# A change to a kernel

A Trainium2 kernel in Tile. Each change is traced through the code before it is run; then its result is given, and at the end why.

## The inputs

From the reference program:

~~~python
D_MODEL = 1024
BATCH = 1
SEQ = 512
DEPTH = 2
DEC_BATCH = 8
DEC_SEQ = 4
PAST_LEN = 2048
PAGE_SIZE = 128
HEAD_DIM = 64
SB_HEADS = 4
SB_WIDTH = SB_HEADS * HEAD_DIM
FOX_HEADS = 4
FOX_WIDTH = FOX_HEADS * HEAD_DIM
SSM_HEADS = 8
SSM_HEAD_DIM = 64
SSM_INNER = SSM_HEADS * SSM_HEAD_DIM
SSM_GROUPS = 2
SSM_STATE = 128
SSM_CONV = 4
SSM_CONV_DIM = SSM_INNER + 2 * SSM_GROUPS * SSM_STATE
SSM_CHUNK = 128
Q_BLOCK = 128
N_BRANCH = 3
FFN_HIDDEN = 4 * D_MODEL
RMS_EPS = 1e-6
NEG_INF = -1e30
DT_MIN = 0.001
DT_MAX = 0.1
SPLIT_SIZES = (SB_WIDTH, SB_WIDTH, SB_WIDTH, FOX_WIDTH, FOX_WIDTH, FOX_WIDTH, FOX_HEADS,
               SSM_INNER, SSM_CONV_DIM, SSM_HEADS, N_BRANCH * D_MODEL)
IN_WIDTH = sum(SPLIT_SIZES)
kernel_name = 'hybrid_stickbreak_ssd_fox_step'
~~~

The reference program's inputs, by name, type and shape:

~~~text
x_prompt: float32 [1, 512, 1024]
x_sample: float32 [8, 4, 1024]
cache_sb_k: float32 [2, 160, 128, 4, 64]
cache_sb_v: float32 [2, 160, 128, 4, 64]
cache_fox_k: float32 [2, 160, 128, 4, 64]
cache_fox_v: float32 [2, 160, 128, 4, 64]
cache_fox_logf: float32 [2, 160, 128, 4]
state_ssm: float32 [2, 8, 8, 64, 128]
state_conv: float32 [2, 8, 3, 1024]
page_table: int32 [8, 16]
norm1_g: float32 [2, 1024]
w_in: float32 [2, 1024, 6156]
b_forget: float32 [2, 4]
conv_w: float32 [2, 4, 1024]
conv_b: float32 [2, 1024]
dt_bias: float32 [2, 8]
a_log: float32 [2, 8]
d_skip: float32 [2, 8]
ssm_norm_g: float32 [2, 512]
w_sb_out: float32 [2, 256, 1024]
w_ssm_out: float32 [2, 512, 1024]
w_fox_out: float32 [2, 256, 1024]
w_o: float32 [2, 1024, 1024]
norm2_g: float32 [2, 1024]
w_up: float32 [2, 1024, 4096]
w_down: float32 [2, 4096, 1024]
final_norm_g: float32 [1024]
~~~

## The kernel

This version passes the check below. Parts that the changes do not touch are left out, as marked.

~~~python
from contextlib import ExitStack
import numpy as np
import concourse.bass as bass
import concourse.tile as tile
from concourse import mybir
F32 = mybir.dt.float32
F32R = mybir.dt.float32r
I32 = mybir.dt.int32
AF = mybir.ActivationFunctionType
OP = mybir.AluOpType
AX = mybir.AxisListType
PSUM = bass.MemoryType.PSUM
DRAM = bass.MemoryType.DRAM
P = 128
D = 1024
KD = D // P
DEPTH = 2
NP = 512
NB = 8
NQ = 4
NS = NB * NQ
T = NP + NS
TH = T // 2
PAST = 2048
PAGE = 128
NPG = PAST // PAGE
HD = 64
HALF = 4 * T
NEG = -1e30
EPS = 1e-6
COL_SB = 0
COL_FX = 768
COL_F = 1536
COL_Z = 1540
COL_XBC = 2052
COL_DT = 3076
COL_GATE = 3084
SLAB_SB, SLAB_FX, SLAB_SMALL, SLAB_Z, SLAB_XBC, SLAB_GATE = 0, 6, 12, 13, 17, 25
LR = NP + 3 + 7 * NB
LA = LR - 3
FFN = 4096
def _constants():
    cols, parts, at = {}, [], 0
    def add(name, a):
        nonlocal at
        b = np.zeros((P, a.shape[1]), np.float32)
        b[:a.shape[0]] = a
        cols[name] = (at, at + a.shape[1])
        parts.append(b)
        at += a.shape[1]
# ... lines 51 to 54 left out
    same = b[:, None] == b[None, :]
# ... lines 56 to 60 left out
    own = rb[:, None] == tb[None, :]
    sb = own & (tq[None, :] < q[:, None])
    fx = own & (tq[None, :] <= q[:, None])
    add("sb01", sb)
    add("sbneg", np.where(sb, 0.0, NEG))
    add("fxneg", np.where(fx, 0.0, NEG))
    add("pick", own & (tq[None, :] == q[:, None]))
    add("qsel", (r[:, None] // 32) == np.arange(4)[None, :])
# ... lines 69 to 71 left out
    sm = (tb[:, None] == tb[None, :]) & (t[:, None] <= t[None, :])
    four = lambda m: np.tile(m, (4, 1))
# ... lines 74 to 83 left out
    add("rep", np.tile(np.eye(P).reshape(P, 4, 1, 32), (1, 1, 4, 1)).reshape(P, 512))
    add("ltri", same & (pg[:, None] < pg[None, :]))
    add("selh", np.arange(4)[:, None] == h[None, :])
    return np.ascontiguousarray(np.concatenate(parts, 1)), cols
def _slabs(w, kb, n):
    depth, rows, columns = w.shape
    w = w.reshape(depth, rows // (kb * P), kb, P, columns // n, n)
    return np.ascontiguousarray(w.transpose(0, 1, 4, 3, 2, 5).reshape(depth, -1, P, kb * n))
PCOL, _at = {}, 0
for _name, _n in (("norm1_g", 8), ("norm2_g", 8), ("conv_w", 32), ("conv_b", 8), ("ssm_norm_g", 4), ("final_norm_g", 8)):
# ... lines 94 to 96 left out
NPC = _at
def _params(inputs):
    g = {n: np.asarray(inputs[n]) for n in ("norm1_g", "norm2_g", "conv_w", "conv_b", "ssm_norm_g", "final_norm_g")}
    pc = np.concatenate([g[n].reshape(-1, P) for n in g]).T
    skip = np.asarray(inputs["d_skip"]).reshape(DEPTH, 4, 2)[:, :, np.arange(P) // 64].transpose(2, 0, 1)
    fb = np.zeros((P, DEPTH, 2), np.float32)
    fb[0:4, :, 0] = np.asarray(inputs["b_forget"]).T
    fb[32:40, :, 0] = np.asarray(inputs["dt_bias"]).T
    fb[32:40, :, 1] = np.asarray(inputs["a_log"]).T
    return np.ascontiguousarray(np.concatenate([pc, skip.reshape(P, -1), fb.reshape(P, -1)], 1))
def _layout(inputs):
    w = np.asarray(inputs["w_in"])
    cols = np.concatenate([np.arange(COL_SB, COL_F), np.arange(COL_F, COL_F + 32), np.arange(COL_DT, COL_DT + 96),
                           np.arange(COL_Z, COL_XBC), np.arange(COL_XBC, COL_DT), np.arange(COL_GATE, w.shape[2])])
    out = {"w_in": _slabs(w[:, :, cols], KD, P)}
    for name, kb, n in (("w_o", KD, P), ("w_up", KD, P), ("w_down", 4, 2 * P), ("w_ssm_out", 4, 2 * P),
                        ("w_sb_out", 2, 4 * P), ("w_fox_out", 2, 4 * P)):
        out[name] = _slabs(np.asarray(inputs[name]), kb, n)
    x = np.concatenate([np.asarray(inputs["x_prompt"]).reshape(NP, D), np.asarray(inputs["x_sample"]).reshape(NS, D)])
    out["x"] = np.ascontiguousarray(x.reshape(2, TH, 2, 4, P).transpose(0, 2, 4, 3, 1))
    h0 = np.asarray(inputs["state_ssm"])
    out["state_ssm"] = np.ascontiguousarray(h0.reshape(DEPTH, 4, 2, 512, P).transpose(0, 1, 4, 2, 3))
    c0 = np.asarray(inputs["state_conv"])
    out["state_conv"] = np.ascontiguousarray(c0.reshape(DEPTH, 24, 8, P).transpose(0, 3, 2, 1))
    out["params"] = _params(inputs)
    for name in ("cache_sb_k", "cache_fox_k"):
        k = np.asarray(inputs[name])
        k = k.reshape(*k.shape[:4], 2, 32)
        out[name] = np.ascontiguousarray(k.transpose(0, 1, 5, 3, 4, 2).reshape(-1, 1024))
    pt = np.asarray(inputs["page_table"])
    p = np.arange(P) // 32
    keys = pt.reshape(2, 4, NPG)[:, p].transpose(1, 2, 0).reshape(P, 2 * NPG)
    values = pt.reshape(NB, 4, 4)[:, :, p].transpose(2, 1, 0).reshape(P, 4 * NB)
    out["page_table"] = np.ascontiguousarray(np.concatenate([keys, values, pt.reshape(P, 1)], 1))
    return out
def _restore(o):
    r = {n: o[n] for n in o if n[:2] in ("p_", "s_")}
    y = o["y"].transpose(0, 4, 1, 3, 2).reshape(T, D)
    r["y_prompt"], r["y_sample"] = y[:NP].reshape(1, NP, D), y[NP:].reshape(NB, NQ, D)
    for n in ("sb_k", "fox_k"):
        k = o[n].transpose(0, 3, 2, 1).reshape(DEPTH, T, 4, HD)
        r["p_" + n], r["s_" + n] = k[:, None, :NP], k[:, NP:].reshape(DEPTH, NB, NQ, 4, HD)
    r["p_ssm"] = o["p_state"].transpose(0, 2, 1).reshape(DEPTH, 1, 8, HD, P)
    r["s_ssm"] = o["s_state"].transpose(0, 1, 3, 4, 2).reshape(DEPTH, NB, 8, HD, P)
    c = o["conv"].transpose(0, 3, 2, 1).reshape(DEPTH, 27, D)
    r["p_conv"], r["s_conv"] = c[:, None, :3], c[:, 3:].reshape(DEPTH, NB, 3, D)
    return tuple(np.ascontiguousarray(r[n]) for n in _RETURNED)
def _trunk(ctx, tc, i, o, cc):
    nc = tc.nc
    act, dve, pool = nc.scalar, nc.vector, nc.gpsimd
    NPOOL = i["cache_sb_v"].shape[1]
    cst = ctx.enter_context(tc.tile_pool(name="cst", bufs=1))
    wp = ctx.enter_context(tc.tile_pool(name="wp", bufs=2))
    hp = ctx.enter_context(tc.tile_pool(name="hp", bufs=11))
    kvp = ctx.enter_context(tc.tile_pool(name="kvp", bufs=9))
    tr = ctx.enter_context(tc.tile_pool(name="tr", bufs=4))
    sm = ctx.enter_context(tc.tile_pool(name="sm", bufs=2))
    ps = ctx.enter_context(tc.tile_pool(name="ps", bufs=1, space=PSUM))
    dr = ctx.enter_context(tc.tile_pool(name="dr", bufs=2, space=DRAM))
    def half(dtype=F32):
        return hp.tile([P, HALF], dtype, tag="half", name="half")
    def blocks(t, n=4):
        return t[:, :n * T].rearrange("p (k t) -> p k t", t=T)
    class Feat:
        def __init__(self, n=KD, dtype=F32, now=True):
            self.n = n
            self.tiles = [blocks(half(dtype)) for _ in range(n // 4 if now else 0)]
        def at(self, k, t0, t1):
            return self.tiles[k // 4][:, k % 4, t0:t1]
    class View:
        def __init__(self, ap):
            self.ap, self.n = ap, ap.shape[1]
        def at(self, k, t0, t1):
            return self.ap[:, k, t0:t1]
    def kv(dtype=F32):
        return kvp.tile([P, 1024], dtype, tag="kv", name="kv")
    def trt():
        return tr.tile([P, 512], F32, tag="tr", name="tr")
    def tst():
        return tr.tile([P, 512], F32, tag="ts", name="ts", bufs=4)
    def gt():
        return tr.tile([P, TH], F32, tag="gt", name="gt", bufs=4)
    def rawt():
        return tr.tile([P, LR], F32, tag="raw", name="raw", bufs=5)
    BANKS = {"g": 2, "z": 2, "t": 1, "o": 1, "s": 1, "a": 1}
    def bank(tag):
        return ps.tile([P, 512], F32, tag=tag, name=tag, bufs=BANKS[tag])
    pe = {"t": 0.0}
    def mm(out, w, x, **kw):
        n = float(np.prod(x.shape[1:]))
        pe["t"] += n * (1 if x.dtype == F32R else 4) * out.shape[0] / P / 2400
        nc.tensor.matmul(out, w, x, **kw)
    def turned(out, x, one):
        pe["t"] += 0.1
        nc.tensor.transpose(out, x, one)
    def weave(*streams):
        live = [dict(g=g, n=n, a=a, b=b, done=0, at=0.0, cond=None) for g, n, a, b in streams]
        while live:
            held = [e for e in live if e["cond"] is None or e["cond"]()]
            ready = [e for e in held if e["at"] <= pe["t"]]
            if not ready:
                pe["t"] = min(e["at"] for e in held)
                continue
            s_ = min(ready, key=lambda e: e["a"] + (e["b"] - e["a"]) * e["done"] / e["n"])
            s_["done"] += 1
            try:
                r = next(s_["g"])
                s_["cond"] = r if callable(r) else None
                s_["at"] = 0.0 if callable(r) else pe["t"] + 0.3 * (r or 0.0)
            except StopIteration:
                live.remove(s_)
    def after(res, key):
        yield lambda: key in res
    def run(g):
        for _ in g:
            pass
    def some(g, n):
        for _ in range(n):
            yield next(g)
    def chain(*gs):
        for g in gs:
            yield from g
    act.preload_act_table_set("natural_log_exp_and_others")
    C = cst.tile([P, cc["reset"][0]], F32, name="C")
# ... lines 221 to 224 left out
    PC = cst.tile([P, NPC + 6 * DEPTH], F32, name="PC")
# ... lines 226 to 228 left out
    nc.gpsimd.dma_start(C[:, :P], i["consts"][:, :P])
    def cv(name, rows=P):
        a, b = cc[name]
        return C[:rows, a:b]
    ident, ones = cv("ident"), cv("ones")
    epsb = cst.tile([P, 1], F32, name="epsb")
    dve.memset(epsb, EPS)
    DSK = PC[:, NPC:NPC + 4 * DEPTH].rearrange("p (l k) -> p l k", l=DEPTH)
    FB = PC[:64, NPC + 4 * DEPTH:].rearrange("p (l n) -> p l n", l=DEPTH)
    sgnb = cst.tile([64, DEPTH], F32, name="sgnb")
    mulc = cst.tile([64, DEPTH], F32, name="mulc")
    idx = [cst.tile([P, 65], I32, name=f"idx{l}") for l in range(DEPTH)]
    def pc(name, l, k):
        c = PCOL[name, l] + k
        return PC[:, c:c + 1]
    def parameters():
        nc.sync.dma_start(C[:, 2 * P:], i["consts"][:, 2 * P:cc["reset"][0]])
        ptl = tr.tile([P, 65], I32, tag="ts", name="ptl", bufs=4)
        setup = trt()
        nc.gpsimd.dma_start(ptl, i["page_table"])
        pages = setup[:, 16:16 + 65]
        dve.tensor_copy(pages, ptl)
        for l in range(DEPTH):
            f = setup[:, 96 + 65 * l:96 + 65 * (l + 1)]
            dve.tensor_scalar(f[:, :64], pages[:, :64], float(l * NPOOL), 32.0, op0=OP.add, op1=OP.mult)
            dve.tensor_scalar(f[:, :64], f[:, :64], cv("rowbase"), None, op0=OP.add)
            dve.tensor_scalar(f[:, 64:], pages[:, 64:], float(l * NPOOL), None, op0=OP.add)
            dve.tensor_copy(idx[l], f)
        for l in range(DEPTH):
            dve.tensor_tensor(sgnb[:, l:l + 1], FB[:, l, 0:1], cv("fsgn", 64), op=OP.mult)
            act.activation(mulc[:, l:l + 1], FB[:, l, 1:2], AF.Exp)
            dve.tensor_scalar(mulc[:, l:l + 1], mulc[:, l:l + 1], -1.0, None, op0=OP.mult)
    krows = {c: i[c] for c in ("cache_sb_k", "cache_fox_k")}
    vrows = {c: i[c].rearrange("l n (s q) h d -> (l n s) (q h d)", q=4) for c in ("cache_sb_v", "cache_fox_v")}
    lrows = i["cache_fox_logf"].rearrange("l n s h -> (l n) (s h)")
    def gather(dst, rows, index):
        nc.gpsimd.indirect_dma_start(dst, None, rows, bass.IndirectOffsetOnAxis(ap=index, axis=0))
    def halves():
        return ((0, 0, TH), (1, TH, T))
    def split(hi, lo, src):
        act.copy(hi, src)
        dve.tensor_tensor(lo, src, hi.bitcast(F32), op=OP.subtract)
    def wsplit(raw, kb, n, keep=False):
        if keep:
            hi, lo = [kv(F32R).rearrange("p (k c) -> p k c", k=kb) for _ in range(2)]
        else:
            hi = wp.tile([P, kb, n], F32R, tag="wh", name="wh")
            lo = wp.tile([P, kb, n], F32R, tag="wl", name="wl")
        act.copy(hi, raw)
        dve.tensor_tensor(lo, raw, hi.bitcast(F32), op=OP.subtract)
        return hi, lo
    def wslab(src, kb, n, keep=False):
        raw = wp.tile([P, kb, n], F32, tag="wr", name="wr", bufs=2)
        nc.sync.dma_start(raw, src.rearrange("p (k c) -> p k c", k=kb))
        return wsplit(raw, kb, n, keep)
    turn = {"n": 0, "tags": ("g",)}
    def unit(w, c0, x, s):
        hi, lo = w
        kb = hi.shape[1]
        t0, t1 = s * TH, (s + 1) * TH
        turn["n"] += 1
        acc = bank(turn["tags"][turn["n"] % len(turn["tags"])])[:, :TH]
        for k in range(kb):
            wh = hi[:, k, c0:c0 + P]
            mm(acc, wh, x[0].at(k, t0, t1), start=k == 0, stop=False)
            mm(acc, wh, x[1].at(k, t0, t1), start=False, stop=False)
        for k in range(kb):
            mm(acc, lo[:, k, c0:c0 + P], x[0].at(k, t0, t1), start=False, stop=k == kb - 1)
        return acc
    def soft(u, src):
        act.activation(u, src, AF.Abs)
        act.activation(u, u, AF.Exp, scale=-1.0)
        act.activation(u, u, AF.Ln, bias=1.0)
    def sigmoid(out, src):
        soft(out, src)
        dve.scalar_tensor_tensor(out, src, 0.0, out, op0=OP.min, op1=OP.subtract)
        act.activation(out, out, AF.Exp)
    def softplus(out, src):
        soft(out, src)
        dve.scalar_tensor_tensor(out, src, 0.0, out, op0=OP.max, op1=OP.add)
    def rsqrt(acc, scale):
        rb = gt()
        act.activation(rb, acc, AF.Ln, scale=scale, bias=epsb)
        act.activation(rb, rb, AF.Exp, scale=-0.5)
        return rb
    def rstd(ssq, scale, n, tag="g"):
        acc = bank(tag)[:, :n]
        mm(acc, ones, ssq)
        return rsqrt(acc, scale)
    def sumsq(ssq, x, k, s):
        src = x.at(k, s * TH, (s + 1) * TH)
        if k == 0:
            act.activation(ssq, src, AF.Square)
        else:
            q = tst()[:, :TH]
            act.activation(q, src, AF.Square)
            dve.tensor_tensor(ssq, ssq, q, op=OP.add)
    def scaled(h, x, gname, l, rb, s):
        t0, t1 = s * TH, (s + 1) * TH
        for k in range(KD):
            u = gt()
            dve.scalar_tensor_tensor(u, x.at(k, t0, t1), pc(gname, l, k), rb, op0=OP.mult, op1=OP.mult)
            split(h[0].at(k, t0, t1), h[1].at(k, t0, t1), u)
    def norm(h, x, gname, l, ssqs, s):
        scaled(h, x, gname, l, rstd(ssqs[s], 1.0 / D, TH, "t"), s)
    def ssq_tiles():
        t = sm.tile([P, T], F32, tag="ssq", name="ssq", bufs=1)
        return t[:, :TH], t[:, TH:], t
    h = Feat(dtype=F32R), Feat(dtype=F32R)
    idle = trt()
    dve.memset(idle, 0.0)
    warm = bank("a")
    for _ in range(5):
# ... lines 342 to 349 left out
    def qkv(res, l, col, h, ko, vo, vT, head):
# ... lines 351 to 353 left out
        vn = tr.tile([P, 5, 256], F32, tag="vn", name="vn", bufs=2)
        qs = sm.tile([P, 2, NS], F32, tag="qs", name="qs")
# ... lines 356 to 383 left out
        nc.sync.dma_start(o["s_" + vo][l].rearrange("b q h d -> (b q) (h d)"), vn[:NS, 4, :])
        res["whole"] = True
    def diag(ap, q0, fill, strict):
        pool.affine_select(ap, ap, pattern=[[-1, P]], compare_op=OP.is_gt if strict else OP.is_ge,
                           fill=fill, base=0, channel_multiplier=1)
    def sb_weights(w, z, n):
        softplus(w[:, :n], z[:, :n])
        diag(w[:, n - P:n], n - P, 0.0, True)
        dve.tensor_tensor_scan(w[:, n - 1::-1] if n == 512 else w[:, :n][:, ::-1],
                               w[:, :n][:, ::-1], w[:, :n][:, ::-1], 0.0, op0=OP.add, op1=OP.bypass)
        dve.tensor_tensor(w[:, :n], z[:, :n], w[:, :n], op=OP.subtract)
        diag(w[:, n - P:n], n - P, NEG, True)
        act.activation(w[:, :n], w[:, :n], AF.Exp)
    def fx_weights(w, z, n, cq, ck):
        dve.scalar_tensor_tensor(w[:, :n], z[:, :n], cq, ck[:, :n], op0=OP.add, op1=OP.subtract)
        diag(w[:, n - P:n], n - P, NEG, False)
        softmax(w[:, :n])
    def softmax(w):
        st = sm.tile([P, 2], F32, tag="st", name="st", bufs=4)
        dve.tensor_reduce(st[:, 0:1], w, axis=AX.X, op=OP.max, negate=True)
        act.activation(w, w, AF.Exp, bias=st[:, 0:1], accum_out=st[:, 1:2])
        dve.reciprocal(st[:, 1:2], st[:, 1:2])
        dve.tensor_scalar(w, w, st[:, 1:2], None, op0=OP.mult)
    def prompt_attention(r, y, weights):
        for c in range(2):
            for b in range(4):
                n = (b + 1) * P
                ws, wts, zs = [], [], [bank("z") for _ in range(2)]
                for e in (1, 0):
                    hr = slice(64 * e, 64 * e + 64)
                    mm(zs[e][:, :n], r["q"][hr, c, b * P:(b + 1) * P], r["kT"][hr, c, :n])
                for e in range(2):
                    ws.append(trt())
                    weights(ws[e], zs[e], n, 2 * c + e, b)
                yield 12.0
                for e in range(2):
                    pt = bank("t")
                    for k in range(b + 1):
                        turned(pt[:, k * P:(k + 1) * P], ws[e][:, k * P:(k + 1) * P], ident)
                    wts.append(trt())
                    act.copy(wts[e][:, :n], pt[:, :n])
                    yield 1.5
                acc = bank("o")[:, :P]
                for k in range(b + 1):
                    for e in range(2):
                        mm(acc[64 * e:64 * e + 64, :], r["vn"][:, k, (2 * c + e) * 64:(2 * c + e) * 64 + 64],
                           wts[e][:, k * P:(k + 1) * P], start=k == 0, stop=k == b)
                act.copy(y[:, c, b * P:(b + 1) * P], acc)
        r["prompt"] = True
    def sample_queries(qs):
        Q = sm.tile([P, 640], F32, tag="Q", name="Q", bufs=1)
        Qs = Q[:, :512].rearrange("p (c u r) -> p c u r", c=4, u=4)
        Qn = Q[:, 512:].rearrange("p (c r) -> p c r", c=4)
        pool.memset(Q, 0.0)
        rep = trt()
        nc.sync.dma_start(rep, i["consts"][:, cc["rep"][0]:cc["rep"][1]])
        b = bank("s")
        for c in range(2):
            for u in range(4):
                mm(b[:, (c * 4 + u) * NS:(c * 4 + u + 1) * NS],
                   rep[:, u * P:(u + 1) * P], qs[:, c, :])
        msk = cv("qsel").unsqueeze(1).unsqueeze(2).to_broadcast([P, 2, 4, 4])
        for c in range(2):
            for u in range(4):
                e = u // 2
                dve.tensor_tensor(
                    Qs[:, c::2, u, e * 16:e * 16 + 16].rearrange("p g (q a) -> p g q a", q=4),
                    b[:, (c * 4 + u) * NS:(c * 4 + u + 1) * NS].rearrange("p (g a q) -> p g q a", g=2, q=4),
                    msk, op=OP.mult)
            for e in range(2):
                r = slice(64 * e, 64 * e + 64)
                act.copy(Qn[r, c::2, e * 16:e * 16 + 16].rearrange("p g (q a) -> p g q a", q=4),
                         qs[r, c, :].rearrange("p (g a q) -> p g q a", g=2, q=4))
        return Qs, Qn
    class Cached:
        def __init__(self, jobs, depth):
            self.jobs, self.tiles, self.depth = list(jobs), [], depth
        def ahead(self, n=None):
            while self.jobs and len(self.tiles) < (self.depth if n is None else n):
                t = kv()
                gather(t, *self.jobs.pop(0))
                self.tiles.append(t)
        def take(self, n):
            self.ahead(n)
            got, self.tiles = self.tiles[:n], self.tiles[n:]
            return got
    def key_jobs(l, kc, c):
        return [(krows[kc], idx[l][:, n:n + 1]) for n in range(8 * c, 8 * c + 8)]
    def value_jobs(l, vc, c):
        return [(vrows[vc], idx[l][:, n:n + 1]) for n in range(32 + NB * c, 32 + NB * (c + 1))]
    def chunk_scores(rows, Qs):
        zb = bank("s")
        for pg in range(4):
            kts = [t.rearrange("p (u j) -> p u j", u=8) for t in rows.take(2)]
            for u in range(4):
                for r in reversed(range(4)):
                    mm(zb[32 * r:32 * r + 32, pg * P:(pg + 1) * P], Qs[:, r, u, :],
                       kts[r // 2][:, (r % 2) * 4 + u, :], start=u == 0, stop=u == 3)
            rows.ahead()
            yield
        return zb
    def regrouped(col):
        b = bank("s")
        mm(b[:, :1], cv("regroup"), col)
        out = sm.tile([P, 1], F32, tag="regroup", name="regroup")
        dve.tensor_copy(out, b[:, :1])
        return out
    def chunk_values(rows, w, acc, first, last):
        wv = w.rearrange("p (n t) -> p t n", t=4)
        b = bank("s")
        for t in range(4):
            turned(b[:, t * P:(t + 1) * P], wv[:, t, :], ident)
        wt = tst()
        act.copy(wt, b)
        yield 1.5
        for g in range(2):
            vs = rows.take(4)
            rows.ahead()
            for t in range(4):
                for a in reversed(range(4)):
                    mm(acc[32 * a:32 * a + 32, g * 256:(g + 1) * 256], wt[:, t * P + a:(t + 1) * P:4],
                       vs[a][:, t * 256:(t + 1) * 256], start=first and t == 0, stop=t == 3 and (first or last and g == 1))
            yield
    def new_scores(Qn, kT):
        zn = bank("s")
        for r in range(4):
            mm(zn[32 * r:32 * r + 32, :NS], Qn[:, r, :], kT[:, r % 2, NP:])
        return zn[:, :NS]
    def new_values(w, vn, stop):
        b = bank("s")
        turned(b[:NS, :P], w, ident)
        wn = gt()[:NS, :P]
        act.copy(wn, b[:NS, :P])
        acc = bank("a")
        for a in range(4):
            mm(acc[32 * a:32 * a + 32, :], wn[:, a::4],
               vn[:NS, 4, :].unsqueeze(1).to_broadcast([NS, 2, 256]), start=True, stop=stop)
        return acc
    def sample_output(os_, y):
        b = bank("s")
        for u in range(4):
            turned(b[:, u * P:(u + 1) * P], os_[:, u * P:(u + 1) * P], ident)
        bv = b.rearrange("p (g c a k h q) -> p g c k h a q", g=2, c=2, a=4, k=2, h=4)
        ys = y[:, :, NP:].rearrange("p c (g n) -> p c g n", g=2)
        for c in range(2):
            for e in range(2):
                hr = slice(64 * e, 64 * e + 64)
                for g in range(2):
                    act.copy(ys[hr, c, g, :].rearrange("p (a q) -> p a q", q=4), bv[hr, g, c, g, 2 * c + e])
    def sb_sample(l, r, y):
        k, v = "cache_sb_k", "cache_sb_v"
        jobs = key_jobs(l, k, 3)
        for c in (2, 1, 0):
            jobs += key_jobs(l, k, c) + value_jobs(l, v, c + 1)
        rows = Cached(jobs + value_jobs(l, v, 0), 7)
        rows.ahead()
        Qs, Qn = sample_queries(r["qs"])
        zn = sm.tile([P, NS], F32, tag="zn", name="zn", bufs=1)
        act.copy(zn, new_scores(Qn, r["kT"]))
        sn = sm.tile([P, NS], F32, tag="sn", name="sn", bufs=1)
        softplus(sn, zn)
        dve.tensor_tensor(sn, sn, cv("sb01"), op=OP.mult)
        dve.tensor_tensor_scan(sn[:, ::-1], sn[:, ::-1], sn[:, ::-1], 0.0, op0=OP.add, op1=OP.bypass)
        dve.tensor_tensor(zn, zn, sn, op=OP.subtract)
        dve.tensor_tensor(zn, zn, cv("sbneg"), op=OP.add)
        act.activation(zn, zn, AF.Exp)
        later = sm.tile([P, 1], F32, tag="later", name="later")
        dve.tensor_copy(later, sn[:, 0:1])
        w = acc = None
        for c in (3, 2, 1, 0):
            zb = yield from chunk_scores(rows, Qs)
            z, sc = tst(), tst()
            act.copy(z, zb)
            softplus(sc, z)
            dve.tensor_tensor_scan(sc[:, ::-1], sc[:, ::-1], sc[:, ::-1], later, op0=OP.add, op1=OP.bypass)
            later = sm.tile([P, 1], F32, tag="later", name="later")
            dve.tensor_copy(later, sc[:, 0:1])
            dve.tensor_tensor(z, z, sc, op=OP.subtract)
            act.activation(z, z, AF.Exp)
            yield
            if c == 3:
                yield lambda: "whole" in r
                acc = new_values(zn, r["vn"], False)
            else:
                yield from chunk_values(rows, w, acc, False, False)
            w = z
        yield 5.0
        yield from chunk_values(rows, w, acc, False, True)
        out = tst()
        dve.tensor_copy(out, acc)
        sample_output(out, y)
        r["sample"] = True
    def fx_sample(l, r, y, sq):
        k, v = "cache_fox_k", "cache_fox_v"
        jobs = key_jobs(l, k, 0)
        for c in (1, 2, 3):
            jobs += key_jobs(l, k, c) + value_jobs(l, v, c - 1)
        rows = Cached(jobs + value_jobs(l, v, 3), 7)
        rows.ahead()
        Qs, Qn = sample_queries(r["qs"])
        ckd, tt, selh = cache_cums(l)
        cn, cq = fox_sample_cums(sq["new"], tt, selh)
        zn = sm.tile([P, NS], F32, tag="zn", name="zn", bufs=1)
        dve.scalar_tensor_tensor(zn, new_scores(Qn, r["kT"]), cq, cn, op0=OP.add, op1=OP.subtract)
        dve.tensor_tensor(zn, zn, cv("fxneg"), op=OP.add)
        def column(tag):
            return sm.tile([P, 1], F32, tag=tag, name=tag)
        least, total = column("low"), column("total")
        dve.tensor_reduce(least, zn, axis=AX.X, op=OP.max, negate=True)
        act.activation(zn, zn, AF.Exp, bias=least, accum_out=total)
        out = tst()
        w = scale = ck = None
        def values():
            acc = bank("a")
            yield from chunk_values(rows, w, acc, True, True)
            dve.scalar_tensor_tensor(out, out, regrouped(scale), acc, op0=OP.mult, op1=OP.add)
        for c in range(4):
            if c % 2 == 0:
                ck = kv()
                for g in range(2):
                    for h in range(4):
                        src = ckd[4 * g:4 * g + 4, h, c * 4:c * 4 + 8].rearrange("a g s -> a (g s)")
                        nc.sync.dma_start(ck[g * 64 + h * 16:g * 64 + h * 16 + 16, :],
                                          src.unsqueeze(0).to_broadcast([4, 4, 1024]))
            zb = yield from chunk_scores(rows, Qs)
            z = tst()
            dve.scalar_tensor_tensor(z, zb, cq, ck[:, (c % 2) * 512:(c % 2) * 512 + 512], op0=OP.add, op1=OP.subtract)
            was, least, part, new, sum_ = least, column("low"), column("part"), column("scale"), total
            total = column("total")
            dve.tensor_reduce(part, z, axis=AX.X, op=OP.max, negate=True)
            dve.tensor_tensor(least, was, part, op=OP.min)
            act.activation(new, was, AF.Exp, scale=-1.0, bias=least)
            act.activation(z, z, AF.Exp, bias=least, accum_out=part)
            dve.scalar_tensor_tensor(total, sum_, new, part, op0=OP.mult, op1=OP.add)
            yield
            if c == 0:
                dve.tensor_copy(out, new_values(zn, r["vn"], True))
            else:
                yield from values()
            w, scale = z, new
        yield 5.0
        yield from values()
        dve.reciprocal(total, total)
        dve.tensor_scalar(out, out, regrouped(total), None, op0=OP.mult)
        sample_output(out, y)
        r["sample"] = True
    def small_rows(res, l, h):
        w = wslab(i["w_in"][l, SLAB_SMALL], KD, P)
        rows = half()[:, :T]
        u = rawt()[:64, :T]
        v = rawt()[:64, :T]
# ... lines 635 to 641 left out
        dve.tensor_scalar(u, v, mulc[:, l:l + 1], None, op0=OP.mult)
        dve.tensor_tensor_scan(rows[:64], reset, u, 0.0, op0=OP.mult, op1=OP.add)
        dve.tensor_copy(rows[64:96], u[:32])
        dve.tensor_copy(rows[96:128], v[32:64])
        dram = dr.tile([40, T], F32, tag="rowsd", name="rowsd")
        nc.sync.dma_start(dram, rows[:40])
        tok = sm.tile([P, 5, 32], F32, tag="tok", name="tok", bufs=1)
        for j in range(5):
            b = bank("t")
            chunk_turned(b[:, :P], rows, j)
            dve.tensor_copy(tok[:, j, :].rearrange("p (a b) -> p a b", b=8),
                            b[:, :P].rearrange("p (a b) -> p a b", b=32)[:, :, :8])
        with nc.allow_non_contiguous_dma(reason="four values per token"):
            nc.sync.dma_start(o["p_fox_logf"][l, 0].rearrange("(j p) h -> p j h", p=P), tok[:, :4, 16:20])
            nc.sync.dma_start(o["s_fox_logf"][l].rearrange("b q h -> (b q) h"), tok[:NS, 4, 16:20])
        new = sm.tile([4, NS], F32, tag="new", name="new")
        dve.tensor_copy(new, rows[:4, NP:])
        res.update(new=new, rowsd=dram, tok=tok)
    def cache_cums(l):
        tri = tst()[:, :2 * P]
        nc.sync.dma_start(tri, i["consts"][:, cc["ltri"][0]:cc["selh"][1]])
        lg = kv()[:, :512]
        gather(lg, lrows, idx[l][:, 64:65])
        lv = lg.rearrange("p (s h) -> p h s", h=4)
        cu = kv()[:, :512]
        c3 = cu.rearrange("p (h s) -> p h s", h=4)
        for h in range(4):
            dve.tensor_tensor_scan(c3[:, h, :], lv[:, h, :], lv[:, h, :], 0.0, op0=OP.add, op1=OP.bypass)
        tot = sm.tile([P, 8], F32, tag="tot", name="tot")
        dve.tensor_copy(tot[:, 0:4], c3[:, :, P - 1])
        b = bank("s")
        mm(b[:, 0:4], tri[:, :P], tot[:, 0:4])
        dve.tensor_copy(tot[:, 4:8], b[:, 0:4])
        for h in range(4):
            dve.tensor_scalar(c3[:, h, :], c3[:, h, :], tot[:, 4 + h:5 + h], None, op0=OP.add)
        dram = dr.tile([NB, 4, NPG, P], F32, tag="ckd", name="ckd")
        for h in range(4):
            nc.sync.dma_start(dram[:, h], c3[:, h, :])
        bt = bank("s")
        mm(bt[:4, :NB], tot[:, 0:4], cv("bones"))
        tt = sm.tile([4, NB], F32, tag="tt", name="tt")
        dve.tensor_copy(tt, bt[:4, :NB])
        return dram, tt, tri[:32, P:]
    def fox_sample_cums(new, tt, selh):
        cs = sm.tile([32, NS], F32, tag="cs", name="cs", bufs=1)
# ... lines 687 to 692 left out
        cn = sm.tile([P, NS + 1], F32, tag="cn", name="cn", bufs=1)
        dve.tensor_copy(cn[:, :NS], b[:, :NS])
        tmp = sm.tile([P, NS], F32, tag="ctmp", name="ctmp", bufs=1)
# ... lines 696 to 698 left out
    def conv_state(l):
        cs = rawt()[:, :KD * 51].rearrange("p (k n) -> p k n", n=51)
        with nc.allow_non_contiguous_dma(reason="three values per batch and feature"):
            nc.sync.dma_start(cs[:, :, :24], i["state_conv"][l])
        return cs
    def samp(ap, off):
        return ap[:, off:off + 7 * NB].rearrange("p (b n) -> p b n", n=7)
    def xbc(res, l, h, cs):
# ... lines 707 to 709 left out
        for m in range(8):
# ... lines 711 to 733 left out
            b2 = b1 + 7 * (NB - 1)
            q7 = lambda ap: ap[:, b1:b2].rearrange("p (b n) -> p b n", n=7)[:, :, :4]
            dve.tensor_tensor(dst[:, NP:T - 4].rearrange("p (b n) -> p b n", n=4), q7(acc), q7(s), op=OP.mult)
            dve.tensor_tensor(dst[:, T - 4:], acc[:, b2:b2 + 4], s[:, b2:b2 + 4], op=OP.mult)
            yield
        with nc.allow_non_contiguous_dma(reason="three values per batch and feature"):
            nc.sync.dma_start(o["conv"][l], co)
        res["conv"] = True
    def gate_unit(w, h, s, out):
        c = gt()
        act.copy(c, unit(w, 0, h, s))
        sigmoid(out, c)
        return c
    def zgate(res, l, h):
        yield lambda: "ssd" in res
        y = res["y"]
        for m in range(4):
            w = wslab(i["w_in"][l, SLAB_Z + m], KD, P)
            for s, t0, t1 in halves():
                sg = gt()
                c = gate_unit(w, h, s, sg)
                dve.tensor_tensor(sg, c, sg, op=OP.mult)
                dve.tensor_tensor(y[:, m, t0:t1], y[:, m, t0:t1], sg, op=OP.mult)
                yield
        res["gate"] = True
    def chunk_turned(out, x, j):
        if j < 4:
            turned(out, x[:, j * P:(j + 1) * P], ident)
        else:
            for p0 in range(0, P, NS):
                mm(out[p0:p0 + NS], x[:, NP:], ident)
    def heads(t, n):
        return t.rearrange("p (h l) -> p h l", l=n)
    def token_layout(xf, tok, j, te):
        x0, x1 = xf.tiles
        b = bank("z")
        for k in range(4):
            chunk_turned(b[:, k * P:(k + 1) * P], x0[:, k], j)
        xd = rawt()[:, :512]
        dtb = tok[:, j, 24:32].unsqueeze(2).to_broadcast([P, 8, 64])
        dve.tensor_tensor(xd.rearrange("p (h d) -> p h d", d=64), b.rearrange("p (h d) -> p h d", d=64),
                          dtb, op=OP.mult)
# ... lines 776 to 784 left out
    def parted(x, name):
        c = cv(name)
        hi = rawt()[:, :x.shape[1]]
        act.copy(hi.bitcast(F32R), x)
        act.activation(hi, hi, AF.Identity, scale=c[:, 1:2])
        out = rawt()[:, :x.shape[1]].bitcast(F32R)
        dve.scalar_tensor_tensor(out, x, c[:, 0:1], hi, op0=OP.mult, op1=OP.add)
        return out
    def ssd_prompt(l, sq):
        x0, x1 = sq["xa"].tiles
        tok, dram = sq["tok"], sq["rowsd"]
        y = x0
        sq["y"] = y
        st = None
        for c in range(4):
            t0 = c * P
            ab = heads(kv(), P)
            nc.sync.dma_start(ab, dram[32:40, t0:t0 + P].partition_broadcast(P))
            seg = heads(kv(), P)
            acol = tok[:, c, 8:16].unsqueeze(2).to_broadcast([P, 8, P])
            dve.tensor_tensor(seg, ab, acol, op=OP.subtract)
            te = sm.tile([P, 16], F32, tag="te", name="te")
            dve.tensor_copy(te[:, 0:8], seg[:, :, P - 1])
            act.activation(te[:, 0:8], te[:, 0:8], AF.Exp)
            pool.affine_select(seg, seg, pattern=[[0, 8], [1, P]], compare_op=OP.is_ge, fill=NEG, base=0,
                               channel_multiplier=-1)
            act.activation(seg, seg, AF.Exp)
            act.activation(ab, ab, AF.Exp)
            dve.tensor_copy(te[:, 8:16], ab[:, :, P - 1])
            yield
            xd, xe, bt = token_layout(sq["xa"], tok, c, te[:, 0:8])
            yield
            b = bank("z")
            for g in range(2):
                mm(b[:, g * P:(g + 1) * P], x1[:, g, t0:t0 + P], x1[:, 2 + g, t0:t0 + P])
            for g in range(2):
                hs = slice(4 * g, 4 * g + 4)
                dve.tensor_tensor(seg[:, hs], seg[:, hs],
                                  b[:, g * P:(g + 1) * P].unsqueeze(1).to_broadcast([P, 4, P]), op=OP.mult)
                if c:
                    pool.tensor_tensor(ab[:, hs], ab[:, hs],
                                      x1[:, 2 + g, t0:t0 + P].unsqueeze(1).to_broadcast([P, 4, P]), op=OP.mult)
            yield
            acc = bank("o")
            for k in range(4):
                for e in range(2):
                    h = 2 * k + e
                    d = acc[64 * e:64 * e + 64, k * P:(k + 1) * P]
                    mm(d, xd[:, h * 64:(h + 1) * 64], seg[:, h, :], start=True, stop=c == 0)
                    if c:
                        mm(d, st[:, h * 64:(h + 1) * 64], ab[:, h, :], start=False, stop=True)
            for k in range(4):
                dve.scalar_tensor_tensor(y[:, k, t0:t0 + P], x0[:, k, t0:t0 + P], DSK[:, l, k:k + 1],
                                         acc[:, k * P:(k + 1) * P], op0=OP.mult, op1=OP.add)
            b = bank("z")
            for g in range(2):
                mm(b[:, g * 256:(g + 1) * 256], bt[:, g * P:(g + 1) * P], xe[:, g * 256:(g + 1) * 256])
            ns = rawt()[:, :512]
            if c == 0:
                dve.tensor_copy(ns, b)
            else:
                dve.tensor_tensor(ns.rearrange("p (h d) -> p h d", d=64), st.rearrange("p (h d) -> p h d", d=64),
                                  te[:, 8:16].unsqueeze(2).to_broadcast([P, 8, 64]), op=OP.mult)
                dve.tensor_tensor(ns, ns, b, op=OP.add)
            st = ns
            yield
        nc.sync.dma_start(o["p_state"][l], st)
        yield
    def ssd_sample(l, sq):
        def state(bh):
            t = kv().rearrange("p (b m) -> p b m", b=2)
            nc.sync.dma_start(t, i["state_ssm"][l, bh])
            return t
        x0, x1 = sq["xa"].tiles
        y, tok, dram = sq["y"], sq["tok"], sq["rowsd"]
        nxt = state(0)
        A = rawt()
        ab = heads(A[:, :256], NS)
        nc.sync.dma_start(ab, dram[32:40, NP:].partition_broadcast(P))
        seg = heads(A[:, 256:512], NS)
        acol = tok[:, 4, 8:16].unsqueeze(2).to_broadcast([P, 8, NS])
        dve.tensor_tensor(seg, ab, acol, op=OP.subtract)
        te = sm.tile([P, 16], F32, tag="te", name="te")
# ... lines 868 to 873 left out
        act.activation(ab, ab, AF.Exp)
        xd, xe, bt = token_layout(sq["xa"], tok, 4, te[:, 0:8])
        b = bank("z")
        for g in range(2):
# ... lines 878 to 887 left out
        ts = sm.tile([P, 4, NS], F32, tag="tsum", name="tsum", bufs=1)
        act.copy(ts, yd)
        xe, bt = parted(xe, "xpart"), parted(bt, "bpart")
        ys = sm.tile([P, 256], F32, tag="ysum", name="ysum", bufs=1)
# ... lines 892 to 932 left out
        for k in range(4):
            dve.scalar_tensor_tensor(y[:, k, NP:], x0[:, k, NP:], DSK[:, l, k:k + 1], ts[:, k, :],
                                     op0=OP.mult, op1=OP.add)
        sq["ssd"] = True
    def ssm_norm(l, sq):
        yield lambda: "gate" in sq
        y = sq["y"]
        out = [Feat(4, F32R), Feat(4, F32R)]
        for s, t0, t1 in halves():
            for g in range(2):
                ssq = gt()
                for k in range(2):
                    sumsq(ssq, View(y[:, 2 * g:2 * g + 2]), k, s)
                yield 1.5
                rb = rstd(ssq, 1.0 / 256, TH)
                for k in (2 * g, 2 * g + 1):
                    u = gt()
                    dve.scalar_tensor_tensor(u, y[:, k, t0:t1], pc("ssm_norm_g", l, k), rb, op0=OP.mult, op1=OP.mult)
                    split(out[0].at(k, t0, t1), out[1].at(k, t0, t1), u)
        sq["out"] = out
    def gate_slab(l, br, m):
        return wslab(i["w_in"][l, SLAB_GATE + br * KD + m], KD, P)
    def first_gates(l, br, h, mixed, ms):
        for m in ms:
            if m % 4 == 0:
                mixed.tiles.append(blocks(half()))
            w = gate_slab(l, br, m)
            for s, t0, t1 in halves():
                gate_unit(w, h, s, mixed.at(m, t0, t1))
                yield
    def first_branch(l, wname, kb, y, mixed, wait):
        yield from wait
        y = y()
        per = 8 // kb
        for m in range(KD):
            if m % per == 0:
                w = wslab(i[wname][l, m // per], kb, per * P)
            for s, t0, t1 in halves():
                b = unit(w, (m % per) * P, y, s)
                dve.tensor_tensor(mixed.at(m, t0, t1), mixed.at(m, t0, t1), b, op=OP.mult)
                yield
    def mix(l, br, wname, kb, y, h, mixed, wait=(), out=None, gates=None):
        per = 8 // kb
        def project(m, s, sg):
            t0, t1 = s * TH, (s + 1) * TH
            b = unit(w["b"], (m % per) * P, y, s)
            dve.tensor_tensor(sg, sg, b, op=OP.mult)
            if out is None:
                dve.tensor_tensor(mixed.at(m, t0, t1), mixed.at(m, t0, t1), sg, op=OP.add)
            else:
                dve.tensor_tensor(sg, mixed.at(m, t0, t1), sg, op=OP.add)
                split(out[0].at(m, t0, t1), out[1].at(m, t0, t1), sg)
        w, todo = {}, []
        for m, s in [(m, s) for m in range(KD) for s in range(2)]:
            if gates and m < gates.n:
                sg = gates.at(m, s * TH, (s + 1) * TH)
            else:
                if s == 0:
                    w["g"] = gate_slab(l, br, m)
                sg = gt()
                gate_unit(w["g"], h, s, sg)
            if m == 0 and s == 1:
                yield from wait
                y = y()
            if todo:
                project(*todo.pop())
            if s == 0 and m % 4 == 0:
                for f in out or ():
                    f.tiles.append(blocks(half(F32R)))
            if s == 0 and m % per == 0:
                w["b"] = wslab(i[wname][l, m // per], kb, per * P)
            todo.append((m, s, sg))
            yield
        project(*todo.pop())
    def branch(y, c0):
        t = half(F32R)[:, :4 * T].rearrange("p (k t) -> p k t", t=T)
        out = View(t[:, 0:2]), View(t[:, 2:4])
        for k in range(2):
            split(out[0].at(k, 0, T), out[1].at(k, 0, T), y[:, c0 + k, :])
        return out
# ... lines 1013 to 1015 left out
            def up(w, m, s):
                t0, t1 = s * TH, (s + 1) * TH
                a = unit(w, 0, h, s)
                r = gt()
                act.activation(r, a, AF.Relu)
                act.activation(r, r, AF.Square)
                split(u[0].at(m, t0, t1), u[1].at(m, t0, t1), r)
            def down(w, m, s):
                t0, t1 = s * TH, (s + 1) * TH
                b = unit(w, (m % 2) * P, u, s)
                dve.tensor_tensor(x.at(m, t0, t1), x.at(m, t0, t1), b, op=OP.add)
                if f == 7:
                    sumsq(ssqs[s], x, m, s)
# ... lines 1029 to 1035 left out
            def slab(m):
                w[m // 2] = wslab(i["w_down"][l, 4 * f + m // 2], 4, 2 * P, f == 7)
            if f < 7:
                for m in range(KD):
                    if m % 2 == 0:
                        slab(m)
                    for s in range(2):
                        down(w[m // 2], m, s)
            else:
                for s in range(2):
                    for m in range(KD):
                        if s == 0 and m % 2 == 0:
                            slab(m)
                        down(w[m // 2], m, s)
                        if s == 1 and m == 1:
                            ready(0)
        ready(1)
    for l in range(DEPTH):
        if l:
            xd = dr.tile([2, P, 4, T], F32, tag="xd", name="xd")
            for u in range(2):
                nc.sync.dma_start(xd[u], x.tiles[u])
        sb, fx, sq = {}, {}, {}
        y = blocks(half())
        gsb = qkv(sb, l, SLAB_SB, h, "sb_k", "sb_v", y[:, 0:2], 3)
        gfx = qkv(fx, l, SLAB_FX, h, "fox_k", "fox_v", y[:, 2:4], 2)
        if l:
            turn["tags"] = ("g",)
        run(some(gsb, 4))
        if not l:
            parameters()
        run(some(gsb, 4))
        cs = conv_state(l)
        ssb = sb_sample(l, sb, y[:, 0:2])
        ckp = {}
        def fxw(w, z, n, hd, b):
            if hd % 2 == 0 and b == 0:
                ckp["t"] = kv().rearrange("p (h t) -> p h t", h=2)
                nc.sync.dma_start(ckp["t"], sq["rowsd"][hd:hd + 2, :NP].partition_broadcast(P))
            fx_weights(w, z, n, sq["tok"][:, b, hd:hd + 1], ckp["t"][:, hd % 2, :])
        sfx = fx_sample(l, fx, y[:, 2:4], sq)
        mixed, fg = Feat(now=False), Feat(4, now=False)
        main = chain(gsb, small_rows(sq, l, h), xbc(sq, l, h, cs), gfx, first_gates(l, 1, h, mixed, range(5)),
                     zgate(sq, l, h), first_gates(l, 1, h, mixed, range(5, KD)),
                     first_branch(l, "w_ssm_out", 4, lambda: sq["out"], mixed, after(sq, "out")),
                     mix(l, 0, "w_sb_out", 2, lambda: branch(y, 0), h, mixed,
                         chain(after(sb, "prompt"), after(sb, "sample"))),
                     first_gates(l, 2, h, fg, range(4)))
        weave((main, 112, 0, 112),
              (chain(after(sq, "conv"), ssd_prompt(l, sq), ssd_sample(l, sq), ssm_norm(l, sq)), 35, 32, 55),
              (chain(after(sb, "whole"), prompt_attention(sb, y[:, 0:2], lambda w, z, n, hd, b: sb_weights(w, z, n))),
               25, 15, 55),
              (ssb, 35, 1, 59),
              (chain(after(fx, "whole"), after(sq, "tok"), after(sb, "sample"), after(sq, "ssd"), sfx), 35, 60, 104),
              (chain(after(fx, "whole"), after(sq, "tok"), prompt_attention(fx, y[:, 2:4], fxw)), 25, 60, 96))
        turn["tags"] = ("g", "z")
        m2 = Feat(now=False), Feat(now=False)
        run(mix(l, 2, "w_fox_out", 2, lambda: branch(y, 2), h, mixed, out=m2, gates=fg))
        x = Feat()
        for u in range(2):
            if l:
                nc.sync.dma_start(x.tiles[u], xd[u])
            else:
                for s in range(2):
                    nc.sync.dma_start(x.tiles[u][:, :, s * TH:(s + 1) * TH], i["x"][s, u])
        ssqs = ssq_tiles()
        h = Feat(now=False), Feat(now=False)
        def merge(w, m, s):
            t0, t1 = s * TH, (s + 1) * TH
            a = unit(w, 0, m2, s)
            dve.tensor_tensor(x.at(m, t0, t1), x.at(m, t0, t1), a, op=OP.add)
            sumsq(ssqs[s], x, m, s)
        ws = {}
        for m in range(4):
            w = wslab(i["w_o"][l, m], KD, P)
            for s in range(2):
                merge(w, m, s)
        for s in range(2):
            for m in range(4, KD):
                if s == 0:
                    ws[m] = wslab(i["w_o"][l, m], KD, P, True)
                merge(ws[m], m, s)
                if s == 1 and m == 4:
                    for u in range(2):
                        h[u].tiles += [blocks(half(F32R)) for _ in range(2)]
                    norm(h, x, "norm2_g", l, ssqs, 0)
        norm(h, x, "norm2_g", l, ssqs, 1)
        ssqs = ssq_tiles()
        if l + 1 < DEPTH:
            hn = Feat(now=False), Feat(now=False)
            def ready(s):
                if s == 0:
                    for u in range(2):
                        hn[u].tiles += [blocks(half(F32R)) for _ in range(2)]
                norm(hn, x, "norm1_g", l + 1, ssqs, s)
            mlp(l, h, x, ssqs, ready)
            h = hn
            continue
        def ready(s):
# ... lines 1135 to 1148 left out
_INS = ["x", "cache_sb_k", "cache_sb_v", "cache_fox_k", "cache_fox_v", "cache_fox_logf", "state_ssm", "state_conv",
        "page_table", "w_in", "w_sb_out", "w_ssm_out", "w_fox_out", "w_o", "w_up", "w_down", "params"]
_OUTS = [("y", (2, 2, P, 4, TH)), ("sb_k", (DEPTH, P, 2, T)), ("fox_k", (DEPTH, P, 2, T)),
         ("p_state", (DEPTH, P, 512)), ("s_state", (DEPTH, 4, P, 2, 512)), ("conv", (DEPTH, P, 8, 27))]
for _g, _b, _t in (("p_", 1, NP), ("s_", NB, NQ)):
    _OUTS += [(_g + "sb_v", (DEPTH, _b, _t, 4, HD)), (_g + "fox_v", (DEPTH, _b, _t, 4, HD)),
              (_g + "fox_logf", (DEPTH, _b, _t, 4))]
_RETURNED = ["y_prompt", "y_sample"] + [_g + n for _g in ("p_", "s_") for n in (
    "sb_k", "sb_v", "fox_k", "fox_v", "fox_logf", "ssm", "conv")]
def kernel(**inputs):
    import concourse.bacc as _bacc
# ... lines 1160 to 1164 left out
    for name in _INS + ["consts"]:
        a = consts if name == "consts" else laid[name] if name in laid else np.ascontiguousarray(inputs[name])
        arrays[f"in_{name}_dram"] = a
        ins[name] = nc.dram_tensor(f"in_{name}_dram", a.shape, mybir.dt.from_np(a.dtype), kind="ExternalInput").ap()
    for n, (name, shape) in enumerate(_OUTS):
        outs[name] = nc.dram_tensor(f"out_{n}_dram", shape, F32, kind="ExternalOutput").ap()
    with tile.TileContext(nc, schedule_with_timeline_sim=True) as tc:
        with ExitStack() as ctx:
            _trunk(ctx, tc, ins, outs, cc)
    r = _run(nc, [arrays], core_ids=[0])
    return _restore({name: np.asarray(r.results[0][f"out_{n}_dram"]) for n, (name, _) in enumerate(_OUTS)})
~~~

## The check

Each version is built for the chip and then run in the instruction-level simulator with its race detector on. The run must end, and the outputs must be finite and agree with the reference within bounds. A version can fail by a data race, a semaphore race, a deadlock, NaN or inf, wrong values, a read of memory that it has not written, or a refusal by the build. The simulator fills memory that was never written with NaN and refuses most reads of bytes that still belong to an earlier tile. Tile gives a tile its slot at its first write; tiles of one tag take their slots in the order in which the code first writes them, while other ready work may be reordered; a deadlock over slots is found when the kernel is built. The race detector takes semaphore waits and drains, with what follows from them, as order. Queue order serves between TensorE's matmuls and transposes, except in the row-tile case below; on another engine it does not order a compute instruction's write after an earlier compute instruction's read, whatever the distance. It also counts as data races, when nothing orders them, two engines on one PSUM bank and 32-partition quadrant, reads included; two matmuls from different row tiles of one tiling mode into one bank and quadrant; and two Pool instructions in which different Q7 cores both read or both write the same 16 partitions, the cores being counted from each operand's start partition. A wait on an engine's compute instruction covers its earlier compute instructions. Most reads of SBUF or PSUM bytes last written under another tensor's name are refused, padding included.

## Change 1, to the kernel above

~~~diff
--- before.py
+++ after.py
@@ -148,7 +148,7 @@
     cst = ctx.enter_context(tc.tile_pool(name="cst", bufs=1))
     wp = ctx.enter_context(tc.tile_pool(name="wp", bufs=2))
     hp = ctx.enter_context(tc.tile_pool(name="hp", bufs=11))
-    kvp = ctx.enter_context(tc.tile_pool(name="kvp", bufs=9))
+    kvp = ctx.enter_context(tc.tile_pool(name="kvp", bufs=4))
     tr = ctx.enter_context(tc.tile_pool(name="tr", bufs=4))
     sm = ctx.enter_context(tc.tile_pool(name="sm", bufs=2))
     ps = ctx.enter_context(tc.tile_pool(name="ps", bufs=1, space=PSUM))
@@ -460,7 +460,7 @@
             self.jobs, self.tiles, self.depth = list(jobs), [], depth
         def ahead(self, n=None):
             while self.jobs and len(self.tiles) < (self.depth if n is None else n):
-                t = kv()
+                t = kvp.tile([P, 1024], F32, tag="cached", name="cached", bufs=5)
                 gather(t, *self.jobs.pop(0))
                 self.tiles.append(t)
         def take(self, n):
@@ -535,7 +535,7 @@
         jobs = key_jobs(l, k, 3)
         for c in (2, 1, 0):
             jobs += key_jobs(l, k, c) + value_jobs(l, v, c + 1)
-        rows = Cached(jobs + value_jobs(l, v, 0), 7)
+        rows = Cached(jobs + value_jobs(l, v, 0), 5)
         rows.ahead()
         Qs, Qn = sample_queries(r["qs"])
         zn = sm.tile([P, NS], F32, tag="zn", name="zn", bufs=1)
@@ -578,7 +578,7 @@
         jobs = key_jobs(l, k, 0)
         for c in (1, 2, 3):
             jobs += key_jobs(l, k, c) + value_jobs(l, v, c - 1)
-        rows = Cached(jobs + value_jobs(l, v, 3), 7)
+        rows = Cached(jobs + value_jobs(l, v, 3), 5)
         rows.ahead()
         Qs, Qn = sample_queries(r["qs"])
         ckd, tt, selh = cache_cums(l)
@@ -1081,13 +1081,14 @@
                      mix(l, 0, "w_sb_out", 2, lambda: branch(y, 0), h, mixed,
                          chain(after(sb, "prompt"), after(sb, "sample"))),
                      first_gates(l, 2, h, fg, range(4)))
-        weave((main, 112, 0, 112),
-              (chain(after(sq, "conv"), ssd_prompt(l, sq), ssd_sample(l, sq), ssm_norm(l, sq)), 35, 32, 55),
-              (chain(after(sb, "whole"), prompt_attention(sb, y[:, 0:2], lambda w, z, n, hd, b: sb_weights(w, z, n))),
-               25, 15, 55),
-              (ssb, 35, 1, 59),
-              (chain(after(fx, "whole"), after(sq, "tok"), after(sb, "sample"), after(sq, "ssd"), sfx), 35, 60, 104),
-              (chain(after(fx, "whole"), after(sq, "tok"), prompt_attention(fx, y[:, 2:4], fxw)), 25, 60, 96))
+        with tc.manual_schedule(engines={mybir.EngineType.PE}):
+            weave((main, 112, 0, 112),
+                  (chain(after(sq, "conv"), ssd_prompt(l, sq), ssd_sample(l, sq), ssm_norm(l, sq)), 35, 32, 55),
+                  (chain(after(sb, "whole"), prompt_attention(sb, y[:, 0:2], lambda w, z, n, hd, b: sb_weights(w, z, n))),
+                   25, 15, 55),
+                  (ssb, 35, 1, 59),
+                  (chain(after(fx, "whole"), after(sq, "tok"), after(sb, "sample"), after(sq, "ssd"), sfx), 35, 60, 104),
+                  (chain(after(fx, "whole"), after(sq, "tok"), prompt_attention(fx, y[:, 2:4], fxw)), 25, 60, 96))
         turn["tags"] = ("g", "z")
         m2 = Feat(now=False), Feat(now=False)
         run(mix(l, 2, "w_fox_out", 2, lambda: branch(y, 2), h, mixed, out=m2, gates=fg))
~~~

### Trace

1. The diff, hunk by hunk.
 - `kvp` goes from `bufs=9` to `bufs=4`. This touches tag "kv", which every call to `kv()` uses.
 - `Cached.ahead` takes its tile from `kvp` under a new tag "cached", `bufs=5`, shape [P, 1024] F32, instead of `kv()`.
 - `sb_sample` sets the depth of `Cached` to 5 instead of 7.
 - `fx_sample` does the same.
 - The `weave(...)` call is wrapped in `tc.manual_schedule(engines={mybir.EngineType.PE})`. The streams, counts and arguments inside are the same, only indented.

2. Space. A kv tile is 1024 × 4 = 4096 bytes per partition. Before: 9 × 4096 = 36864. After: 4 × 4096 + 5 × 4096 = 36864. There is no growth, so the first two hunks move slots from a common tag to two separate ones.

3. The new name "cached". Its writer is `gather(t, *self.jobs.pop(0))`, which fills all 1024 columns of 128 partitions. The rows are 1024 wide: keys by `reshape(-1, 1024)`, values by 32 positions × 4 heads × 64 = 8192 elements over `(s q)` with q=4, giving rows of 4 × 256 = 1024. Readers are the matmuls in `chunk_scores` and `chunk_values`, under the same tile. An indirect DMA into SBUF issued from GpSimd is legal, and the operands stay as F32 matmul inputs. Nothing is read before its gather.

4. Do five cached slots suffice? `chunk_scores` does `rows.take(2)`, matmuls, then `rows.ahead()`: 5 tiles, 2 taken, 3 left, 2 more gathered after the readers are written. `chunk_values` does `vs = rows.take(4)` and then `rows.ahead()` before its matmuls: 1 left, 4 more gathers named, 9 tiles with 5 slots. Those four gathers wait for slots of `vs`. The matmuls that free them need `wt` and `vs`, both already produced from earlier work, and not the new gathers. The waits run from gather to matmul only, so no cycle arises. In the last trip `self.jobs` is empty and `ahead` does nothing. `fx` begins after `after(sb, "sample")`, by which point all sb tiles have readers written.

5. `kv()` inside the woven part. `ssd_prompt` makes `ab` and `seg` per chunk; two chunks fill four slots, and chunk c's tiles end within that chunk. `fxw` holds one `ckp["t"]` for a pair of heads. `cache_cums` holds `lg` and `cu`, whose last accessors lie within it, and `fx_sample` holds `ck` for two chunks. `ssd_sample` uses `state`, with lines partly left out; its full demand cannot be formed. Among the printed users no set above four is held simultaneously by one stream.

6. The PE order. With the PE held to written order, is any matmul written before one whose result it needs? The generators write consumers after producers, and `after(...)` conditions guard the cross-stream reads. The Trainium skill says MATMULs start and complete in program order anyway. What else the wrapper does is not shown in the printed lines and carries no finding.

7. The remaining users of `kv()` lie outside the wrapper: `wsplit` with `keep`:
 `hi, lo = [kv(F32R).rearrange("p (k c) -> p k c", k=kb) for _ in range(2)]`.
 The shape is 8 × 128 = 1024 columns, one whole kv tile each, two per slab. In the layer loop:
 `for s in range(2): for m in range(4, KD): if s == 0: ws[m] = wslab(i["w_o"][l, m], KD, P, True)` then `merge(ws[m], m, s)`.
 For s=0 the slabs m=4, 5, 6, 7 are made: 8 kv tiles. For s=1 each is read again. So `ws[4]` lives from its write until the matmuls of `merge(ws[4], 4, 1)`, which are written after `merge(ws[7], 7, 0)`. Eight tiles are live at once; nine slots held them, four do not.

8. Does the shortage close itself by reordering? Slots, once older kv tiles are free:
 - m=4: hi and lo take slots 1 and 2.
 - m=5: hi and lo take slots 3 and 4.
 - m=6: `act.copy(hi, raw)` is the first write of a fifth tile. It needs a release of a tile of `ws[4]` or `ws[5]`. The earliest last accessor is a matmul of `merge(ws[4], 4, 1)` or of `merge(ws[5], 5, 1)`.

 Could `merge(ws[4], 4, 1)` be scheduled ahead of `merge(ws[6], 6, 0)`? Its inputs are `ws[4]`, `m2`, the second half of `x` and `ssqs[1]`, so no data edge to m=6 holds it. Its output, though, is a bank from `unit`.

9. The banks. `turn["tags"] = ("g", "z")` was set before, and `turn["n"]` alternates the tag each call. Call tags in order, with A and B for the two: (4,0)=A, (5,0)=B, (6,0)=A, (7,0)=B, (4,1)=A, (5,1)=B, (6,1)=A, (7,1)=B. Tiles of one tag are first written in the order in which the code writes them. So the bank of (4,1) is first written after the bank of (6,0), whatever slots "g" and "z" (two each) have free, and the bank of (5,1) after that of (7,0).
 The cycle is then:
 - (4,1)'s first matmul waits for (6,0)'s first matmul by the order of tag A.
 - (6,0)'s first matmul reads `ws[6]` hi, so it waits for the copy that writes it.
 - that copy waits for a kv slot.
 - the slot waits for the last readers in (4,1) or (5,1). The latter is after (7,0), which needs `ws[7]`, whose kv tiles come after those of `ws[6]`.

 No member can go first. It occurs for l=0, right after the first four `merge` pairs, independent of timing.

10. Could the release of a kv tile precede (4,1)? A tile's release depends on all its accessors, and `merge(ws[m], m, s)` with s=1 reads `hi[:, k, c0:c0 + P]` and `lo[...]` of the same tile. So no.

11. The same pattern appears in `mlp`, where `slab(m)` passes `f == 7` as `keep`: `w_down` slabs of 4 × 256 = 1024 columns, four of them, 8 kv tiles, with s=0 running over all m before s=1. The bank order through `unit` stops this too, though some lines of `mlp` are left out; the finding does not need it.

12. Weighing. The cached tag, space and PE order show no printed fault. The kept `w_o` slabs require 8 kv slots where 4 exist, and the second-half matmuls that would free them are ordered behind those needing the missing slabs. This is certain on every schedule and is a slot deadlock, to be found as the kernel is built, before any simulation of values. The forecast is a deadlock.

Verdict before the run: it deadlocks (chance of passing: 3 in 100).

### Result

The version deadlocked.

~~~text
DeadlockException: Deadlock detected!
Tile Q_16056 (needed by I-16057, InstMemset from kernel.py::437) is waiting for a slot of tag 'Q' (without tag= or offset=, a tile's tag is its name) of pool 'sm' (bufs=1); all of that tag's slots are held by Q_12323.
Tile cached_12384 (needed by I-12387, InstDMACopy from kernel.py::265) is waiting for a slot of tag 'cached' (without tag= or offset=, a tile's tag is its name) of pool 'kvp' (bufs=5); all of that tag's slots are held by cached_12303, cached_12307, cached_12311, cached_12315, cached_12319.
Tile kv_7503 (needed by I-7505, InstTensorCopy from kernel.py::277) is waiting for a slot of tag 'kv' (without tag= or offset=, a tile's tag is its name) of pool 'kvp' (bufs=4); all of that tag's slots are held by kv_7433, kv_7434, kv_7468, kv_7469.
Tile wr_7768 (needed by I-7769, InstDMACopy from kernel.py::282) is waiting for a slot of tag 'wr' (without tag= or offset=, a tile's tag is its name) of pool 'wp' (bufs=2); all of that tag's slots are held by wr_7501, wr_7536.
If the tiles on a line above must be live at the same time, raise bufs= for their tag or give some of them another tag.
  line 1172, in kernel: with tile.TileContext(nc, schedule_with_timeline_sim=True) as tc:
~~~

## Trying a fix

Steps 7 to 9 found it: kv_7433, kv_7434, kv_7468 and kv_7469 are hi and lo of `ws[4]` and `ws[5]`; kv_7503 is `ws[6]`'s hi. The wr, cached and Q lines follow. Placing lo in idle "cached" serves both kept sets, `w_down`'s included.

~~~diff
--- before.py
+++ after.py
@@ -271,5 +271,6 @@
     def wsplit(raw, kb, n, keep=False):
         if keep:
-            hi, lo = [kv(F32R).rearrange("p (k c) -> p k c", k=kb) for _ in range(2)]
+            low = kvp.tile([P, 1024], F32R, tag="cached", name="cached", bufs=5)
+            hi, lo = [t.rearrange("p (k c) -> p k c", k=kb) for t in (kv(F32R), low)]
         else:
             hi = wp.tile([P, kb, n], F32R, tag="wh", name="wh")
~~~

Each kept set now needs four "kv" and four "cached" slots, of four and five. Both sets are written outside the weave, after that layer's gathers, so no reader waits on a later tile. Space stays at nine tiles. The remaining risks are layer 1's woven part, the left-out final `ready`, and a value or race fault from the PE order that no run has reached. A pass is likely. Chance of passing: 85 in 100.

The patched version passed the check.

The run confirms that the division of kept tiles passes in both layers, the woven parts included; the patched version was not run on a chip. It cures the fault: four `hi` tiles fit four "kv" slots and four `lo` tiles fit five "cached" slots. It keeps the whole change and nine tiles of space, but later gathers may wait for `lo` slots. No run tested the `w_down` set apart from `w_o`.

## Why change 1 failed

The rule that decides the case comes from the check: a tile takes its slot at its first write, and tiles of one tag are first written in the order of the code. A later second-half bank therefore cannot pass the earlier bank of its tag to free a kept slab. Before the change, nine slots of tag "kv" held all eight kept tiles, so no such release was needed.

On a chip. The build stops while the instructions are being ordered, so no program exists and nothing reaches a chip.

The trace in hindsight. The forecast was right. Steps 7 to 9 decided it: eight kv tiles against four slots, and the bank order keeping the second half from going early.

Step 3 is false in "32 positions × 4 heads × 64 = 8192 elements": a value page is 128 × 4 × 64 = 32768 elements, 32 rows of 1024. The row width that it gives is correct.

Step 11 names a second shortage, in `mlp`, which is partly left out and was not run separately; the patched version routes it through the same lines of `wsplit`. The pass also settles, for the check, the doubts about the cached depth and the wrapper, neither of which the patch touched.

To carry over. When a shared tag's slots are divided between tags, recount the users of each tag, including helpers outside the edited lines, by the tiles that must be live at once because no reader can free one before the later ones are written. A loop that revisits its tiles in a second pass is one such case.
